# A change to a kernel

A Trainium2 kernel in raw Bass for eight cores. Each change is traced through the code before it is run; then its result is given, and at the end why.

## The inputs

From the reference program:

~~~python
D_MODEL = 2048
BATCH = 16
SEQ = 256
DEPTH = 1
DEC_BATCH = 4
DEC_SEQ = 2048
PAST_LEN = 512
GRID_W = 64
N_HEADS_A = 16
HEAD_DIM_A = 64
WIDTH_A = N_HEADS_A * HEAD_DIM_A
NA_ROWS = 8
NA_COLS = 16
N_GROUPS_B = 8
GROUP_DIM_B = 128
WIDTH_B = N_GROUPS_B * GROUP_DIM_B
CHUNK = 128
MIX_WIDTH = WIDTH_A + WIDTH_B
IN_WIDTH = 3 * WIDTH_A + 2 * WIDTH_B
D_FF = 5632
N_MOD = 9
EPS = 1e-6
Q_BLOCK = 128
NEG_INF = -1e30
def setup_inputs(seed: int = 0) -> dict:
    key = jax.random.key(seed)
    ks = jax.random.split(key, 26)
    f32 = jnp.float32
    D, L = D_MODEL, DEPTH
    def nrm(k, shape, s):
        return jax.random.normal(k, shape, f32) * s
    def gain(k, shape):
        return 1.0 + 0.01 * jax.random.normal(k, shape, f32)
    return {
        "x_prompt": nrm(ks[0], (BATCH, SEQ, D), 1.0),
        "x_sample": nrm(ks[1], (DEC_BATCH, DEC_SEQ, D), 1.0),
        "cache_k": nrm(ks[2], (DEC_BATCH, L, PAST_LEN, N_HEADS_A, HEAD_DIM_A), 1.0),
        "cache_v": nrm(ks[3], (DEC_BATCH, L, PAST_LEN, N_HEADS_A, HEAD_DIM_A), 1.0),
        "c": nrm(ks[4], (DEC_BATCH, D), 1.0),
        "c_ctx": nrm(ks[5], (D,), 1.0),
        "w_ada": nrm(ks[6], (L, D, N_MOD * D), 0.1 * D ** -0.5),
        "b_ada": nrm(ks[7], (L, N_MOD * D), 0.01),
        "ffn1_norm": gain(ks[8], (L, D)),
        "ffn1_w_gate": nrm(ks[9], (L, D, D_FF), D ** -0.5),
        "ffn1_w_up": nrm(ks[10], (L, D, D_FF), D ** -0.5),
        "ffn1_w_down": nrm(ks[11], (L, D_FF, D), D_FF ** -0.5),
        "mix_norm": gain(ks[12], (L, D)),
        "w_in": nrm(ks[13], (L, D, IN_WIDTH), D ** -0.5),
        "rpb": nrm(ks[14], (L, N_HEADS_A, 2 * NA_ROWS - 1, 2 * NA_COLS - 1), 0.1),
        "gmlp_norm": gain(ks[15], (L, WIDTH_B)),
        "w_s": nrm(ks[16], (L, N_GROUPS_B, CHUNK, CHUNK), CHUNK ** -0.5),
        "b_s": gain(ks[17], (L, N_GROUPS_B, CHUNK)),
        "out_norm_a": gain(ks[18], (L, WIDTH_A)),
        "out_norm_b": gain(ks[19], (L, WIDTH_B)),
        "w_out": nrm(ks[20], (L, MIX_WIDTH, D), MIX_WIDTH ** -0.5),
        "ffn2_norm": gain(ks[21], (L, D)),
        "ffn2_w_gate": nrm(ks[22], (L, D, D_FF), D ** -0.5),
        "ffn2_w_up": nrm(ks[23], (L, D, D_FF), D ** -0.5),
        "ffn2_w_down": nrm(ks[24], (L, D_FF, D), D_FF ** -0.5),
        "final_norm": gain(ks[25], (D,)),
    }
~~~

## The kernel

This version passes the check below. Parts that the changes do not touch are left out, as marked.

~~~python
import contextlib
import numpy as np
import concourse.bass as bass
import concourse.mybir as mybir
from concourse.bass_utils import run_bass_kernel_spmd
F32 = mybir.dt.float32
BF16 = mybir.dt.bfloat16
AF = mybir.ActivationFunctionType
ALU = mybir.AluOpType
AX = mybir.AxisListType
D = 2048
DFF = 5632
NFG = 22
# ... lines 14 to 37 left out
    def up(self, key):
        self.value += self.step
        self.at[key] = self.value
        return self.sem, self.step
# ... lines 42 to 57 left out
    def wait_ge(self, sig, key):
        value = 1 if self.first else sig.at[key]
        if self.first or self.met.get(sig, 0) < value:
            self.met[sig] = value
            self.h.wait_ge(sig.sem, value)
class Group:
    pass
def weave(main, *sides):
    state = [[gen, start, start, every, 0] for gen, start, every in sides]
    m = 0
    for _ in main:
        for s in state:
            while s[0] is not None and s[1] <= m:
                if next(s[0], "end") == "end":
                    s[0] = None
                s[4] += 1
                s[1] = s[2] + s[4] * s[3]
        m += 1
    for s in state:
        if s[0] is not None:
            for _ in s[0]:
                pass
# ... lines 80 to 82 left out
def ffn_order(nunits, lead):
    done = 0
# ... lines 85 to 133 left out
def mixin_plan(g):
# ... lines 135 to 140 left out
    def add(kind, **kw):
# ... lines 142 to 173 left out
        ev.bank = g.turn_bank % 8
# ... lines 175 to 179 left out
        elif kind in ("u", "vg"):
            free[ev.bank] = [("mx_ev_act", (ev.i, "cp"))]
        elif kind == "gs":
            free[ev.bank] = [("n_rstd", ("ms", 1, g.tiles_own.index(ev.tile)))]
# ... lines 184 to 253 left out
class Builder:
# ... lines 255 to 296 left out
    def f32(self, kb, n):
        off = int(kb * 256)
        assert off * 4 == kb * 1024 and off + n <= WORDS, (kb, n)
        return self.arena[:, off:off + n]
# ... lines 301 to 304 left out
    def bank(self, b, n=512):
        return self.ps[:, b * 512:b * 512 + n]
# ... lines 307 to 312 left out
    def site(self, name, sq, rstd, ntmp, Dn):
        z = Group()
# ... lines 315 to 320 stand in the diff
        self.ident = f32(0, 128)
        self.onesb = b16(0.5, 128)
        self.modT = f32(0.75, 288).rearrange("p (s m) -> p s m", s=2)
        self.coef = f32(1.875, 160).rearrange("p (s k c) -> p s k c", s=2, k=5)
        self.gains_t = f32(2.5, 64).rearrange("p (k c) -> p k c", k=4)
# ... lines 326 to 331 stand in the diff
        self.sq4 = [b16(H0 + 32 + 4 * k, 2048).rearrange("p (r t) -> p r t", r=4) for k in range(2)]
        self.xSH = f32(X0, 16 * 1280).rearrange("p (c t) -> p c t", c=16)
# ... lines 334 to 347 left out
        self.psq = b16(T0 + 8, 512).rearrange("p (c t) -> p c t", c=4)
        self.n2 = self.site("n2", [b16(T0 + k, 512) for k in range(4)],
# ... lines 350 to 355 stand in the diff
        g = self.GS = Group()
        g.name, g.isS, g.nsub_all, g.nts = "S", True, 10, 8
        g.tiles_all, g.tiles_own = self.sh, self.sh[:2]
        g.hsub = lambda dc, ts: hS[ts // 4][:, dc, (ts % 4) * 128:(ts % 4 + 1) * 128]
        g.n = self.n2
# ... lines 361 to 382 left out
        self.p1 = self.site("p1", None, [self.rstdP], [f32(72, 512), f32(82, 512)], D)
        self.p1.sets = (0, 0)
# ... lines 385 to 389 left out
        self.F1P.fin, self.F1P.fin_banks, self.F1P.sites = self.p2, (6,), ("p1",)
# ... lines 391 to 432 left out
        self.s2 = [self.tile("s%d" % k, 1, 512, lambda dc, k=k: self.xS2[:, dc, 512 * k:512 * k + 512],
                             lambda dc, k=k: h2[k][:, dc, :], 512 * k) for k in range(2)]
# ... lines 435 to 440 stand in the diff
        self.tp2 = self.tile("p", 0, 512, lambda dc: xP2[dc // 8][:, dc % 8, :], lambda dc: hP2[:, dc, :])
# ... lines 442 to 447 stand in the diff
        self.rstd4 = [f32(T0 + 10 + 0.125 * k, 4) for k in range(3)]
        self.fgain = f32(4, 2048)
        self.ostage = [f32(kb, 2048) for kb in [12, 20, 28] * 3 + [G0, G0 + 8, G0 + 16]]
    def ffn(self, name, which, tiles, gkb, akb, weights, gk, mode, lead):
        F = Group()
        F.name, F.which, F.tiles, F.weights, F.gk, F.mode, F.lead = name, which, tiles, weights, gk, mode, lead
        F.units = [(fg, t) for fg in range(NFG) for t in range(len(tiles))]
        F.wg = [self.b16(gkb + 4 * k, 2048).rearrange("p (c f) -> p c f", c=16) for k in range(3)]
        F.wu = [self.b16(gkb + 12 + 4 * k, 2048).rearrange("p (c f) -> p c f", c=16) for k in range(3)]
        F.wd = [self.b16(WD0 + 8 * k, 4096).rearrange("p (fc d) -> p fc d", fc=2) for k in range(2)]
        F.sg = self.f32(akb, 512)
        F.actb = [self.b16(akb + 2 + 2 * k, 1024).rearrange("p (fc t) -> p fc t", fc=2) for k in range(3)]
        F.fin = None
# ... lines 461 to 486 left out
    def sp_program(self, e):
        S = self.S
# ... lines 489 to 499 left out
        for k in range(2):
            e.wait_ge(S("n_tmp"), ("n2", "s%d" % k, 15))
            e.h.dma_start(out=self.xscr[:, :, 512 * k:512 * k + 512], in_=self.xSH[:, :, 512 * k:512 * k + 512]).then_inc(
                *S("xs_out%d" % k, True).up("all"))
        e.wait_ge(S("n_tmp"), ("n2", "s2", 15))
# ... lines 505 to 509 left out
        e.wait_ge(S("n_h"), ("n2", "s2", 15))
# ... lines 511 to 517 left out
        e.wait_ge(S("mx_mm"), ("S", g.plan[-1].i))
        for k in range(4):
            e.h.dma_start(out=self.xP1[:, 4 * k:4 * k + 4, :], in_=self.xpscr[:, 4 * k:4 * k + 4, :]).then_inc(*S("xp_in%d" % k, True).up("p1"))
# ... lines 521 to 532 left out
        for ev in g.stores:
            e.wait_ge(S("mx_ev_" + ev.st), ("P", ev.i, "st"))
# ... lines 535 to 540 left out
        e.wait_ge(S("gm_out"), ("P", 3, 1, 0))
        e.wait_ge(S("mx_mm"), ("P", g.plan[-1].i))
# ... lines 543 to 548 left out
        e.wait_ge(S("fu_mm"), ("f2", len(self.F2.units) - 3, 1))
# ... lines 550 to 560 left out
    def sp_ph(self, e, k):
        S = self.S
        if k < 2:
            e.wait_ge(S("gv_vn"), ("S", 3))
        else:
            e.wait_ge(S("n_tmp"), ("p1", "p", 2 * k - 3))
        e.h.dma_start(out=self.phst[k % 2], in_=self.xpscr[:, 2 * k:2 * k + 2, :]).then_inc(*S("ph_in%d" % (k % 2), True).up(k))
    def sp_xs(self, e, k):
        S = self.S
        e.h.dma_start(out=self.xS2[:, 2 * k:2 * k + 2, :], in_=self.xscr[:, 2 * k:2 * k + 2, :]).then_inc(*S("xs_in%d" % k, True).up("all"))
    def sp_eb(self, e, k):
        S = self.S
# ... lines 573 to 576 left out
    def sp_prompt_in(self, e):
        S = self.S
        e.wait_ge(S("n_h"), ("n1", "s2", 15))
        for k in range(9):
# ... lines 581 to 585 left out
            if k:
                ts, half = divmod(k - 1, 2)
                e.wait_ge(S("pp_ev_act"), k - 1)
                e.wait_ge(S("pp_ev_dve"), k - 1)
                e.h.dma_start(out=self.xpscr[:, half * 8:half * 8 + 8, ts * 128:(ts + 1) * 128], in_=self.pout).then_inc(*S("pp_out", True).up(k - 1))
        e.wait_ge(S("pp_out", True), 7)
    def pool_program(self, e):
        S = self.S
        F = self.F1S
# ... lines 595 to 610 left out
        for si in range(5, 20):
            self.pool_slab(e, g, si)
            if si == 5:
                e.wait_ge(S("xs_out0", True), "all")
                e.wait_ge(S("xs_out1", True), "all")
                e.wait_ge(S("n_tmp"), ("n2", "s2", 15))
                e.h.dma_start(out=g.wsT, in_=self.w_sT_s.rearrange("p (g i) -> p g i", g=8)).then_inc(*S("ws_S", True).up("all"))
        vlast = [ev.i for ev in g.plan if ev.kind == "v"][-1]
        F = self.F1P
        done = self.slab_done(g)
        e.wait_ge(S("mx_mm"), ("S", vlast))
        e.h.dma_start(out=self.cvb, in_=self.cv.rearrange("(s p) c -> p s c", p=128)).then_inc(*S("cv_in", True).up("all"))
        for which, k, slab in ((0, 0, 15), (0, 1, 15), (0, 2, 16), (1, 0, 16), (1, 1, 17), (1, 2, 17)):
            self.pool_gu(e, F, which, k, ("S", done[slab]))
        self.pool_wd(e, F, 0, ("S", done[18]))
        self.pool_wd(e, F, 1, ("S", done[19]))
        weave(self.pool_ffn(e, F, self.GP), (self.pool_prefetch(e), 312, 14))
        g = self.GP
        e.wait_ge(S("sa_pv"), NS - 1)
        e.h.dma_start(out=g.wsT, in_=self.w_sT.rearrange("p (g i) -> p g i", g=8)).then_inc(*S("ws_P", True).up("all"))
        for si in range(5, 20):
# ... lines 632 to 656 stand in the diff
    def pool_out(self, e, t):
        S = self.S
        e.wait_ge(S("fg_in", True), "all")
        for st in range(4):
            o = self.ostage[4 * t + st]
            for q in range(4):
                if YSIDE[16 * t + 4 * st + q] == "act":
# ... lines 664 to 669 stand in the diff
        done = {ev.si: ev.i for ev in g.plan if ev.last_of_slab and ev.si is not None}
        if g.isS:
            kb = [ev.i for ev in g.plan if ev.kind == "kb"][-1]
            done.update({si: kb for si in range(4)})
        else:
            done.update({0: 0, 1: 0})
        return done
    def pool_slab(self, e, g, si):
        S = self.S
        if si >= 5:
            e.wait_ge(S("mx_mm"), (g.name, self.slab_done(g)[si - 5]))
# ... lines 681 to 684 left out
    def pool_wo(self, e, j):
        S = self.S
        slot = self.wo_slot(j)
        e.h.dma_start(out=self.wo[slot], in_=self.w_out[j % 8].rearrange("p (c f) -> p c f", c=16)).then_inc(
            *S("sl_in%d" % slot, True).up(("o", j)))
    def pool_prefetch(self, e):
        S = self.S
# ... lines 692 to 697 left out
        S = self.S
# ... lines 699 to 712 left out
        S = self.S
# ... lines 714 to 720 left out
    def pool_gu(self, e, F, up, hc, after):
        S = self.S
        if after is not None:
            e.wait_ge(S("mx_mm"), after)
        dst = (F.wu if up else F.wg)[hc % 3]
        e.h.dma_start(out=dst, in_=F.weights[up][hc].rearrange("p (c f) -> p c f", c=16)).then_inc(
            *S("%s_w%s%d" % (F.name, "gu"[up], hc % 3), True).up(hc))
    def pool_wd(self, e, F, fg, after):
        S = self.S
        if after is not None:
            e.wait_ge(S("mx_mm"), after)
        e.h.dma_start(out=F.wd[fg % 2], in_=F.weights[2][fg].rearrange("p (fc d) -> p fc d", fc=2)).then_inc(
            *S("%s_wd%d" % (F.name, fg % 2), True).up(fg))
    def pool_ffn(self, e, F, nxt):
        S, f = self.S, F.name
        nt = len(F.tiles)
        for what, u, i in ffn_order(len(F.units), F.lead):
            if what == "mark":
# ... lines 739 to 744 stand in the diff
                e.wait_ge(S("fd_mm"), (f, u, 15))
                if fg + 2 < NFG:
                    self.pool_wd(e, F, fg + 2, None)
                elif nxt is not None:
                    self.pool_slab(e, nxt, fg + 2 - NFG + 3)
            elif what == "gu" and i % 16 == 15:
                for fc, up in ([(0, 0), (0, 1), (1, 0), (1, 1)] if u == 0 else [(i // 32, i // 16 % 2)]):
                    if u == 0 and i < 63:
                        continue
                    hc = 2 * fg + fc
                    if hc + 3 < 2 * NFG:
                        e.wait_ge(S("fu_mm" if up else "fg_mm"), (f, u, fc))
                        self.pool_gu(e, F, up, hc + 3, None)
    def pe_program(self, e):
        S = self.S
# ... lines 760 to 774 left out
        e.wait_ge(S("fd_acc"), ("f1s", len(self.F1S.units) - 1, 15))
        for t in range(3):
            e.wait_ge(S("n_rstd"), ("n2", "s%d" % t))
# ... lines 778 to 780 left out
        weave(self.pe_ffn(e, self.F1P), (self.pe_attn_s(e), 0, 1.75))
        e.wait_ge(S("fd_acc"), ("f1p", len(self.F1P.units) - 1, 15))
        e.wait_ge(S("n_rstd"), ("p2", "p"))
        e.wait_ge(S("n_rstd"), ("ms", 0, 0))
        e.wait_ge(S("n_rstd"), ("ms", 0, 1))
        self.pe_mixin(e, self.GP)
        self.pe_mixin_end(e, self.GP)
        weave(self.pe_mixout(e, "S", self.s2, self.ms, 0, self.s3, (2, 3)), (self.pe_attn_p(e), 0, 2.5))
        run(self.pe_mixout(e, "P", [self.tp2], self.mp, 8, self.p3, (5,)))
        e.wait_ge(S("mo_acc"), ("P", 15, 0))
# ... lines 791 to 797 stand in the diff
            for k in range(a, b):
                self.pe_ada(e, k)
            yield
    def pe_x_in(self, e, ts):
        S = self.S
        e.wait_ge(S("x_in%d" % (ts % 3), True), ts)
        for q in range(4):
            k = 4 * ts + q
            if XPREV[k] is not None:
# ... lines 807 to 811 left out
    def pe_norm1(self, e, t, groups):
        S = self.S
        e.wait_ge(S("c_ones"), "all")
        n = self.sh[t].n
        if t:
            e.wait_ge(S("n_rstd"), ("n1", "s%d" % (t - 1)))
        for gr in groups:
            e.wait_ge(S("n_sq"), ("n1", t, gr))
# ... lines 820 to 822 left out
            mm.then_inc(*S("n_sum").up(("n1", t, gr)))
    def pe_ada(self, e, a):
        S = self.S
# ... lines 826 to 828 left out
        if a in (8, 16, 24, 28, 32, 48):
            e.wait_ge(S("mod_ev"), (16 + {8: 0, 16: 4, 24: 8, 28: 12, 32: 14, 48: 16}[a], 1))
        j = ADA[a]
        for dc in range(16):
# ... lines 833 to 843 left out
    def pe_prompt_in(self, e):
        S = self.S
        for k in range(9):
# ... lines 847 to 851 left out
            if k:
                e.wait_ge(S("pp_ev_act"), k - 1)
                e.wait_ge(S("pp_ev_dve"), k - 1)
# ... lines 855 to 864 left out
    def pe_prompt_sum(self, e, k, part):
        S = self.S
        ts, half = divmod(k, 2)
        if k == 0 and part == 0:
            e.wait_ge(S("n_rstd"), ("n1", "s2"))
# ... lines 870 to 874 left out
    def pe_stat(self, e, z, t, dc, n, bank, first, stop):
        S = self.S
        k = z.at_pe
        z.at_pe += 1
# ... lines 879 to 884 stand in the diff
        z.at_pe += 1
        e.wait_ge(S("n_sq"), (z.name, t, dc))
        for st in range(4):
            mm = e.h.matmul(self.bank(4 + t % 2)[:, 4 * t + st:4 * t + st + 1], lhsT=z.sq[k % 4][:, st * 128:(st + 1) * 128],
                            rhs=self.onesb[:, 0:1], start=dc == 0 and st == 0, stop=dc == 15 and st == 3, skip_group_check=True)
        mm.then_inc(*S("n_sum").up((z.name, t, dc)))
    def pe_ffn(self, e, F):
        S, f = self.S, F.name
        units = F.units
        downs, late = [], []
        for what, u, i in ffn_order(len(units), F.lead):
            if what == "mark":
                yield
                continue
            fg, t = units[u]
            T = F.tiles[t]
            n = T.n
            if what == "gu":
# ... lines 903 to 924 left out
                continue
            k = len(downs)
            if i == 0:
                e.wait_ge(S("%s_wd%d" % (f, fg % 2), True), fg)
# ... lines 929 to 931 left out
            for fc in range(2):
                mm = e.h.matmul(self.bank(2 + k % 2, n), lhsT=F.wd[fg % 2][:, fc, i * 128:(i + 1) * 128],
                                rhs=F.actb[u % len(F.actb)][:, fc, 0:n], start=fc == 0, stop=fc == 1)
# ... lines 935 to 940 stand in the diff
        for t, i in late:
            self.pe_ffn_stat(e, F, t, i)
    def pe_ffn_stat(self, e, F, t, dc):
        S = self.S
        T = F.tiles[t]
        if F is self.F2:
# ... lines 947 to 959 stand in the diff
            if ev.kind == "kb":
                T = ev.tile
                for dc in range(16):
                    e.wait_ge(S("n_h"), (g.n.name, T.name, dc))
                    for b in range(8):
                        si = b // 2
                        if dc == 0:
                            e.wait_ge(S("sl_in%d" % si, True), (nm, si))
                            for name, key in ev.prevs[b] or []:
                                e.wait_ge(S(name), (nm,) + key)
                        mm = e.h.matmul(self.bank(b, T.n), lhsT=g.slots[si][:, dc, (b % 2) * 128:(b % 2 + 1) * 128], rhs=T.h(dc),
                                        start=dc == 0, stop=dc == 15)
                mm.then_inc(*S("mx_mm").up((nm, ev.i)))
# ... lines 973 to 975 left out
            if ev.kind == "kc":
# ... lines 977 to 982 left out
                mm.then_inc(*S("mx_mm").up((nm, ev.i)))
                continue
            for name, key in ev.prev or []:
                e.wait_ge(S(name), key if name in ("gm_add", "n_rstd") else (nm,) + key)
            if ev.kind == "gs":
                t = g.tiles_own.index(ev.tile)
                for k in range(8):
                    e.wait_ge(S("n_sq"), ("ms", 1, t, k))
                    mm = e.h.matmul(self.bank(ev.bank), lhsT=self.onesb, rhs=self.gsq[k], start=k == 0, stop=k == 7)
                mm.then_inc(*S("n_sum").up(("ms", 1, t)))
                continue
            if ev.kind == "kx":
# ... lines 995 to 998 left out
                mm.then_inc(*S("mx_mm").up((nm, ev.i)))
                continue
            if ev.kind == "ck":
# ... lines 1002 to 1005 left out
                mm.then_inc(*S("mx_mm").up((nm, ev.i)))
# ... lines 1007 to 1025 left out
            mm.then_inc(*S("mx_mm").up((nm, ev.i)))
    def pe_mixin_end(self, e, g):
        S, nm = self.S, g.name
# ... lines 1029 to 1031 left out
        S, g = self.S, self.GS
# ... lines 1033 to 1062 left out
    def pe_half_norm(self, e, z, banks):
        S = self.S
        prior = None
        for gi in range(len(z.groups) + 1):
            for k in range(8):
                if prior is not None:
                    pg, pk = prior
                    sq = z.at_pe
                    z.at_pe += 1
                    e.wait_ge(S("n_sq"), (z.name,) + z.groups[pg] + (pk,))
                    e.h.matmul(self.bank(banks[pg]), lhsT=self.onesb, rhs=z.sq[sq % 4], start=pk == 0, stop=pk == 7).then_inc(
# ... lines 1074 to 1077 left out
        S, g = self.S, self.GP
# ... lines 1079 to 1104 left out
            yield
        yield from self.pe_half_norm(e, self.mp, (4, 5))
# ... lines 1107 to 1113 stand in the diff
            j = j0 + d // 2
            e.wait_ge(S("sl_in%d" % self.wo_slot(j), True), ("o", j))
            for t, T in enumerate(tiles):
                if cnt >= 2:
                    e.wait_ge(S("mo_acc"), keys[cnt - 2])
                for mc in range(16):
# ... lines 1120 to 1124 left out
                    if mc == 15:
                        mm.then_inc(*S("mo_mm").up((nm, d, t)))
                        keys.append((nm, d, t))
# ... lines 1128 to 1140 stand in the diff
        e.wait_ge(S("fd_acc"), ("f2", len(self.F2.units) - 3 + t, 15))
        for st in range(4):
            for q in range(4):
                k = 16 * t + 4 * st + q
                if YPREV[k] is not None:
                    pt, pr = divmod(YPREV[k], 16)
                    e.wait_ge(S("y_ev_" + YSIDE[YPREV[k]]), (pt,) + divmod(pr, 4))
                if YBANKS[k] == 4:
                    e.wait_ge(S("n_rstd"), ("fin", 2))
                for r in range(4):
                    mm = e.h.transpose(self.bank(YBANKS[k])[:, r * 128:(r + 1) * 128], T.x(4 * q + r)[:, st * 128:(st + 1) * 128], self.ident)
                mm.then_inc(*S("y_mm").up((t, st, q)))
                yield
    def act_program(self, e):
        S = self.S
# ... lines 1156 to 1158 left out
        s0, s1, s2 = self.sh
# ... lines 1160 to 1173 left out
        for a, b in MOD1:
            run(self.act_apply(e, self.n1, self.sh, range(a, b)))
        weave(self.act_ffn(e, self.F1S), (self.act_prompt_in(e), 160, 30))
        self.act_mixin(e, self.GS)
        weave(self.act_ffn(e, self.F1P), (self.act_attn_s(e), 0, 1.75))
        self.act_mixin(e, self.GP)
        weave(self.act_mixout(e, "S", self.s2, self.s3), (self.act_attn_p(e), 0, 2.5))
        weave(self.act_mixout(e, "P", [self.tp2], self.p3), (self.act_apply(e, self.s3, self.s2), 0, 1.9))
        N = len(self.F2.units)
        weave(self.act_ffn(e, self.F2), (self.act_apply(e, self.p3, [self.tp2]), 0, 1.5),
              (self.act_out(e, 0), 16 * (N - 1) + 6, 0.6), (self.act_out(e, 1), 16 * N + 6, 0.7))
        run(self.act_out(e, 2))
    def act_x_in(self, e, a, b):
        S = self.S
# ... lines 1188 to 1192 left out
    def act_norm1(self, e, t, ts, groups):
        S = self.S
# ... lines 1195 to 1197 left out
        for gr in groups:
            if gr >= 2:
                e.wait_ge(S("n_sum"), ("n1", t, gr - 2))
            elif t:
                e.wait_ge(S("n_sum"), ("n1", t - 1, gr + 2))
            e.h.activation(self.sq4[gr % 2][:, :, 0:n], self.xSH[:, 4 * gr:4 * gr + 4, 512 * t:512 * t + n], AF.Square).then_inc(
                *S("n_sq").up(("n1", t, gr)))
    def act_rstd1(self, e, t):
        n = self.sh[t].n
        e.wait_ge(self.S("n_sum"), ("n1", t, 3))
        self.act_rstd(e, self.n1.rstd[t][:, 0:n], self.bank(7, n), D, ("n1", "s%d" % t))
    def act_rstd(self, e, out, sums, Dn, key):
        S = self.S
        e.h.activation(out, sums, AF.Ln, scale=1.0 / Dn, bias=self.eps_t).then_inc(*S("n_ln").up(key))
        e.wait_ge(S("n_ln"), key)
        e.h.activation(out, out, AF.Exp, scale=-0.5).then_inc(*S("n_rstd").up(key))
    def act_apply(self, e, z, tiles, chunks=range(16)):
        S = self.S
        for T in tiles:
            if z is self.p1:
                e.wait_ge(S("gm_out"), ("S", 3, 1, 1))
            for dc in chunks:
                e.wait_ge(S("n_tmp"), (z.name, T.name, dc))
                e.h.activation(T.h(dc), z.ntmp[dc % 2][:, 0:T.n], AF.Identity, bias=self.mod(T.s, z.sets[1])[:, dc:dc + 1]).then_inc(
                    *S("n_h").up((z.name, T.name, dc)))
# ... lines 1223 to 1233 stand in the diff
            e.wait_ge(S("pp_tr"), k)
            if k:
                e.wait_ge(S("pp_out", True), k - 1)
            e.h.copy(self.pout[:, 0:4, :], self.bank(5).rearrange("p (r t) -> p r t", r=4)).then_inc(*S("pp_ev_act").up(k))
            yield
            for part in range(2):
                if part:
                    e.wait_ge(S("pp_sum"), (k, 0))
                elif k:
                    e.wait_ge(S("pp_sum"), (k - 1, 1))
                e.wait_ge(S("pp_ev_dve" if part else "pp_ev_act"), k)
                e.h.activation(self.psq, self.pout[:, 4 * part:4 * part + 4, :], AF.Square).then_inc(*S("pp_sq").up((k, part)))
# ... lines 1246 to 1248 left out
    def act_ffn(self, e, F):
        S, f = self.S, F.name
        units = F.units
        prior = None
        for what, u, i in ffn_order(len(units), F.lead):
            if what == "mark":
                yield
                continue
            fg, t = units[u]
            T = F.tiles[t]
            if what == "gu":
                if (u == 0 and i == 63) or (u > 0 and i % 32 == 15):
                    for fc in (range(2) if u == 0 else [i // 32]):
                        e.wait_ge(S("fg_mm"), (f, u, fc))
                        if prior is not None:
                            e.wait_ge(S("f_act"), prior)
                        e.h.activation(F.sg[:, 0:T.n], self.bank(2 * fc if u == 0 else 0, T.n), AF.Silu if F.mode == "silu" else AF.Tanh,
                                       scale=1.0 if F.mode == "silu" else 0.5).then_inc(*S("f_silu").up((f, u, fc)))
# ... lines 1267 to 1273 stand in the diff
                    e.wait_ge(S("sa_mix"), NS - 1)
                if F is self.F1S and t == 0 and i == 0:
                    e.wait_ge(S("pp_out", True), 7)
                self.act_square(e, F.fin, (F.fin.name, T.name if F is not self.F2 else t, i), T.x(i), T.n)
        if F.fin is not None:
            self.act_ffn_rstd(e, F, len(F.tiles) - 1)
    def act_ffn_rstd(self, e, F, t):
        S = self.S
        T, z = F.tiles[t], F.fin
        if F is self.F2:
            e.wait_ge(S("n_sum"), ("fin", t, 15))
            self.act_rstd(e, self.rstd4[t], self.bank(4 + t % 2)[:, 4 * t:4 * t + 4], D, ("fin", t))
            return
        e.wait_ge(S("n_sum"), (z.name, T.name, 15))
# ... lines 1288 to 1297 left out
    def act_mixin(self, e, g):
        S, nm = self.S, g.name
        tiles = list(g.tiles_all)
# ... lines 1301 to 1303 left out
        for ev in g.plan:
            if ev.kind == "kc":
                e.wait_ge(S("mx_mm"), (nm, ev.i))
# ... lines 1307 to 1310 left out
            if ev.kind == "kb":
                e.wait_ge(S("mx_mm"), (nm, ev.i))
# ... lines 1313 to 1320 left out
            if ev.kind == "u":
                e.wait_ge(S("mx_mm"), (nm, ev.i))
                e.h.activation(g.gu[:, 2 * (ev.si - 4) + ev.cc, ev.tile.tok:ev.tile.tok + ev.tile.n], self.bank(ev.bank, ev.tile.n),
                               AF.Gelu_apprx_tanh).then_inc(*S("mx_ev_act").up((nm, ev.i, "cp")))
            elif ev.kind == "vg":
                s, ts = ev.si - 8, ev.ts
                n = s * g.nts + ts
                e.wait_ge(S("mx_mm"), (nm, ev.i))
# ... lines 1329 to 1334 left out
                e.h.activation(g.gsq[n % 2], g.gv[s % 2][:, ts, :], AF.Square).then_inc(*S("gv_sq").up((nm, s, ts)))
# ... lines 1336 to 1340 left out
            elif ev.kind == "gsq":
                t = g.tiles_own.index(ev.tile)
                if t:
                    e.wait_ge(S("n_sum"), ("ms", 1, t - 1))
                for k in range(8):
                    e.wait_ge(S("gm_out"), (nm, k // 2, k % 2, t))
                    e.h.activation(self.gsq[k], g.gu[:, k, t * 512:t * 512 + 512], AF.Square).then_inc(*S("n_sq").up(("ms", 1, t, k)))
            elif ev.kind == "gs":
                t = g.tiles_own.index(ev.tile)
                e.wait_ge(S("n_sum"), ("ms", 1, t))
# ... lines 1351 to 1354 left out
            elif ev.kind in ("q", "v", "ck", "kx") and ev.side == "act":
                e.wait_ge(S("mx_mm"), (nm, ev.i))
                dst, src = self.mix_dst(g, ev)
                e.h.copy(dst, src).then_inc(*S("mx_ev_act").up((nm, ev.i, "cp")))
# ... lines 1359 to 1365 left out
            if ev.st == "act":
                e.wait_ge(S("mx_mm"), (nm, ev.i))
# ... lines 1368 to 1372 left out
        S = self.S
# ... lines 1374 to 1385 left out
        S = self.S
# ... lines 1387 to 1410 left out
    def act_half_norm(self, e, z):
        for gi in range(len(z.groups) + 1):
            for k in range(8):
                if gi and k == 2:
                    key = (z.name,) + z.groups[gi - 1]
                    e.wait_ge(self.S("n_sum"), key + (7,))
# ... lines 1417 to 1422 left out
        S = self.S
# ... lines 1424 to 1443 left out
    def act_mixout(self, e, nm, tiles, z):
        S = self.S
        for d in range(16):
            for t, T in enumerate(tiles):
                for _ in range(3):
                    yield
                e.wait_ge(S("mo_acc"), (nm, d, t))
                self.act_square(e, z, (z.name, T.name, d), T.x(d), T.n)
                yield
        for t, T in enumerate(tiles):
            e.wait_ge(S("n_sum"), (z.name, T.name, 15))
            self.act_rstd(e, z.rstd[t], self.bank((2 + t) if nm == "S" else 5, T.n), D, (z.name, T.name))
    def act_out(self, e, t):
        S = self.S
# ... lines 1458 to 1466 left out
    def out_place(self, e, t, st):
        S = self.S
        k = 4 * t + st
        e.wait_ge(S("n_rstd"), ("fin", t))
        e.wait_ge(S("fu_mm"), ("f2", len(self.F2.units) - 2, 1))
        if 3 <= k < 9:
            e.wait_ge(S("y_out%d" % (k % 3), True), k - 3)
        if k >= 9:
            e.wait_ge(S("fu_mm"), ("f2", len(self.F2.units) - 1, 1))
    def dve_program(self, e):
        S = self.S
        e.h.memset(self.eps_t, EPS).then_inc(*S("c_eps").up("all"))
        e.h.memset(self.onesb, 1.0).then_inc(*S("c_ones").up("all"))
        s0, s1, s2 = self.sh
# ... lines 1481 to 1484 left out
        run(self.dve_apply(e, self.n1, self.sh, range(*MOD1[0])))
        for k in range(1, 5):
            self.dve_mod1(e, k)
# ... lines 1488 to 1493 stand in the diff
        weave(self.dve_mixout(e, "S", self.s2), (self.dve_attn_p(e), 0, 2.5))
        weave(self.dve_mixout(e, "P", [self.tp2]), (self.dve_apply(e, self.s3, self.s2), 0, 1.9))
        N = len(self.F2.units)
        weave(self.dve_ffn(e, self.F2), (self.dve_apply(e, self.p3, [self.tp2]), 0, 1.5),
              (self.dve_out(e, 0), 16 * (N - 1) + 6, 0.6), (self.dve_out(e, 1), 16 * N + 6, 0.7))
        run(self.dve_out(e, 2))
    def dve_x_in(self, e, a, b):
        S = self.S
# ... lines 1502 to 1506 left out
    def dve_mod1(self, e, k):
        S = self.S
# ... lines 1509 to 1511 left out
        for s in range(2):
            e.wait_ge(S("mod_ev"), (16 + a, s))
            e.h.scalar_tensor_tensor(self.coef[:, s, 0, a:b], self.mod(s, 1)[:, a:b], 1.0, self.gains_t[:, 0, a:b], ALU.add, ALU.mult).then_inc(
                *S("coef").up(("n1", k, s)))
        e.wait_ge(S("coef"), ("n1", k, 1))
    def dve_ada(self, e, j0, j1, after):
        S = self.S
        e.wait_ge(S("ada_mm"), after)
        psv = self.bank(4)[:, 0:288].rearrange("p (j s) -> p j s", s=2)
        for s in range(2):
            e.h.tensor_tensor(self.modT[:, s, j0:j1], psv[:, j0:j1, s], self.bada_t[:, j0:j1], ALU.add).then_inc(*S("mod_ev").up((j0, s)))
    def dve_ada_side(self, e):
        S = self.S
# ... lines 1525 to 1527 left out
        for s in range(2):
            e.wait_ge(S("mod_ev"), (32, s))
# ... lines 1530 to 1532 left out
    def dve_ada_rest(self, e):
        S = self.S
# ... lines 1535 to 1537 left out
        for s in range(2):
            e.wait_ge(S("mod_ev"), (48, s))
            for kk, mi, gi in ((2, 4, 1), (3, 7, 2)):
                e.h.scalar_tensor_tensor(self.coef[:, s, kk, :], self.mod(s, mi), 1.0, self.gains_t[:, gi, :], ALU.add, ALU.mult)
            e.h.tensor_scalar(self.coef[:, s, 4, :], self.mod(s, 8), 0.5, None, ALU.mult).then_inc(*S("coef").up("rest" if s else "rest0"))
        e.wait_ge(S("coef"), "rest")
        yield
    def dve_apply(self, e, z, tiles, chunks=range(16)):
        S = self.S
        for T in tiles:
            ti = int(T.name[1:] or 0) if T.name != "p" else 0
            e.wait_ge(S("n_rstd"), (z.name, T.name))
            for dc in chunks:
                if z is self.p1 and dc % 2 == 0:
                    e.wait_ge(S("ph_in%d" % (dc // 2 % 2), True), dc // 2)
                if z.count >= 2:
                    e.wait_ge(S("n_h"), z.tmps[z.count - 2])
                z.tmps.append((z.name, T.name, dc))
                z.count += 1
                e.h.scalar_tensor_tensor(z.ntmp[dc % 2][:, 0:T.n], T.x(dc), self.coef[:, T.s, z.sets[0], dc:dc + 1], z.rstd[ti][:, 0:T.n],
                                         ALU.mult, ALU.mult).then_inc(*S("n_tmp").up((z.name, T.name, dc)))
                yield
    def dve_prompt_in(self, e):
        S = self.S
        for k in range(8):
# ... lines 1563 to 1566 left out
            e.h.tensor_copy(self.pout[:, 4:8, :], self.bank(6).rearrange("p (r t) -> p r t", r=4)).then_inc(*S("pp_ev_dve").up(k))
# ... lines 1568 to 1570 left out
    def dve_ffn(self, e, F):
        S, f = self.S, F.name
# ... lines 1573 to 1575 left out
        for what, u, i in ffn_order(len(units), F.lead):
# ... lines 1577 to 1579 left out
            fg, t = units[u]
# ... lines 1581 to 1606 left out
            elif F is self.F1P:
                e.wait_ge(S("xp_in%d" % (i // 4), True), "p1")
            e.h.scalar_tensor_tensor(T.x(i), self.bank(2 + nd % 2, n), self.coef[:, T.s, F.gk, i:i + 1], T.x(i), ALU.mult, ALU.add).then_inc(
                *S("fd_acc").up((f, u, i)))
            nd += 1
    def dve_gate(self, e, F, u, fc):
        S = self.S
        n = F.tiles[F.units[u][1]].n
        e.wait_ge(S("f_silu"), (F.name, u, fc))
        e.h.scalar_tensor_tensor(F.sg[:, 0:n], F.sg[:, 0:n], 1.0, self.bank(2 * fc if u == 0 else 0, n), ALU.add, ALU.mult).then_inc(
            *S("f_s1").up((F.name, u, fc)))
    def dve_mixin(self, e, g):
        S, nm = self.S, g.name
        tiles = list(g.tiles_all)
# ... lines 1621 to 1625 left out
        for ev in g.plan:
            if ev.kind == "kc":
                e.wait_ge(S("mx_mm"), (nm, ev.i))
# ... lines 1629 to 1631 left out
            elif ev.kind == "kb":
                e.wait_ge(S("mx_mm"), (nm, ev.i))
# ... lines 1634 to 1641 left out
            elif ev.kind == "vg":
# ... lines 1643 to 1645 left out
                if s >= 2 and ts == 0:
                    e.wait_ge(S("n_rstd"), ("gv", nm, s - 2))
                e.h.tensor_reduce(g.gss[s % 2][:, 2 * ts:2 * ts + 2], g.gsq[n % 2].rearrange("p (g c) -> p g c", g=2), AX.X, ALU.add).then_inc(
# ... lines 1649 to 1651 left out
            elif ev.kind == "gm":
# ... lines 1653 to 1657 left out
                key = (nm, s, ev.gg, ev.half)
                e.h.tensor_tensor(g.gtmp[k].rearrange("p (s i) -> p s i", s=4), self.bank(ev.bank).rearrange("p (s i) -> p s i", s=4),
                                  g.bs[:, gr * 128:(gr + 1) * 128].unsqueeze(1).broadcast_to([128, 4, 128]), ALU.add).then_inc(
                    *S("gm_add").up(key))
                e.wait_ge(S("gm_add"), key)
                c0 = 512 * ev.half
                e.h.tensor_tensor(g.gu[:, gr, c0:c0 + 512], g.gtmp[k], g.gu[:, gr, c0:c0 + 512], ALU.mult).then_inc(*S("gm_out").up(key))
            elif ev.kind in ("q", "v", "ck", "kx") and ev.side == "dve":
                e.wait_ge(S("mx_mm"), (nm, ev.i))
                dst, src = self.mix_dst(g, ev)
                e.h.tensor_copy(dst, src).then_inc(*S("mx_ev_dve").up((nm, ev.i, "cp")))
# ... lines 1669 to 1677 left out
            if ev.st == "dve":
                e.wait_ge(S("mx_mm"), (nm, ev.i))
# ... lines 1680 to 1683 left out
    def dve_vn(self, e, g, s):
        S, nm = self.S, g.name
        e.wait_ge(S("n_rstd"), ("gv", nm, s))
# ... lines 1687 to 1696 left out
        S, g = self.S, self.GS
# ... lines 1698 to 1731 left out
    def dve_half(self, e, z, half, t, k, part, rstd):
        S = self.S
        e.wait_ge(S("n_rstd"), (z.name, half, t))
        part = part[:, k, t * 512:t * 512 + 512]
        e.h.scalar_tensor_tensor(part, part, self.gmix_t[:, 8 * half + k:8 * half + k + 1], rstd, ALU.mult, ALU.mult).then_inc(
            *S("n_hm").up((z.name, half, t, k)))
    def dve_attn_p(self, e):
        S, g = self.S, self.GP
# ... lines 1740 to 1748 left out
    def dve_mixout(self, e, nm, tiles):
        S = self.S
        cnt = 0
        for d in range(16):
            for t, T in enumerate(tiles):
                for _ in range(3):
                    yield
                e.wait_ge(S("mo_mm"), (nm, d, t))
                if nm == "S":
                    e.wait_ge(S("xs_in%d" % (d // 2), True), "all")
                else:
                    e.wait_ge(S("xp_in%d" % (d // 4), True), "p2")
                e.h.scalar_tensor_tensor(T.x(d), self.bank(cnt % 2, T.n), self.mod(T.s, 5)[:, d:d + 1], T.x(d), ALU.mult, ALU.add).then_inc(
                    *S("mo_acc").up((nm, d, t)))
                cnt += 1
                yield
    def dve_out(self, e, t):
        S = self.S
# ... lines 1767 to 1791 left out
    T = np.full((16, 2, 64, 20, 64), NEG, np.float32)
# ... lines 1793 to 1878 left out
~~~

## The check

Each version is built for the chip and then run in the instruction-level simulator with its race detector on. The run must end, and the outputs must be finite and agree with the reference within bounds. A version can fail by a data race, a semaphore race, a deadlock, NaN or inf, wrong values, a read of memory that it has not written, or a refusal by the build. The simulator fills memory that was never written with NaN and refuses most reads of bytes that still belong to an earlier tile.

## Change 1, to the kernel above

~~~diff
--- before.py
+++ after.py
@@ -315,6 +315,7 @@
         z.name, z.sq, z.rstd, z.ntmp, z.Dn = name, sq, rstd, ntmp, Dn
         z.at_pe = z.count = 0
         z.squares, z.tmps = [], []
+        z.pooled, z.adds = (), 0
         return z
     def layout(self):
         f32, b16 = self.f32, self.b16
@@ -326,6 +327,7 @@
         self.gmix_t = f32(2.75, 16)
         self.bada_t = f32(2.8125, 144)
         self.cvec_t = f32(3.375, 32)
+        self.ones32 = f32(2.8125, 128)
         self.scT = b16(3.5, 32)
         self.eps_t = f32(3.5625, 1)
         self.stage = [f32(kb, 2048) for kb in (WD0, WD0 + 8, G1 + 12)]
@@ -350,6 +352,7 @@
                             [f32(T0 + 4, 512), f32(T0 + 6, 512), f32(T0 + 8, 256)],
                             [f32(A0, 512), f32(A0 + 2, 512)], D)
         self.n2.sets = (2, 3)
+        self.n2.pooled = ("s0", "s1")
         self.F1S = self.ffn("f1s", 1, self.sh, G0, A0, (self.w1g, self.w1u, self.w1d), 1, "silu", 9)
         self.F1S.actb += [b16(G1 + 12 + 2 * k, 1024).rearrange("p (fc t) -> p fc t", fc=2) for k in range(6)]
         self.F1S.fin, self.F1S.fin_banks, self.F1S.sites = self.n2, (5, 6, 7), ("n1", "n1", "n1")
@@ -435,6 +438,7 @@
         self.s3 = self.site("s3", [b16(T0 + k, 512) for k in range(4)], [f32(T0 + 4, 512), f32(T0 + 6, 512)],
                             [f32(116, 512), f32(118, 512)], D)
         self.s3.sets = (3, 6)
+        self.s3.pooled = ("s0", "s1")
         xP2 = [f32(100, 4096).rearrange("p (c t) -> p c t", c=8), f32(164, 4096).rearrange("p (c t) -> p c t", c=8)]
         self.xP2 = xP2
         hP2 = b16(180, 8192).rearrange("p (c t) -> p c t", c=16)
@@ -442,6 +446,7 @@
         self.p3 = self.site("p3", [b16(T0 + k, 512) for k in range(4)], [f32(T0 + 8, 512)],
                             [f32(T0 + 4, 512), f32(T0 + 6, 512)], D)
         self.p3.sets = (3, 6)
+        self.p3.pooled = ("p",)
         self.F2 = self.ffn("f2", 2, self.s2 + [self.tp2], G0, 116, (self.w2g, self.w2u, self.w2d), 4, "silu", 1)
         self.fin = self.site("fin", [b16(T0 + k, 512) for k in range(4)], None, None, D)
         self.F2.fin, self.F2.fin_banks, self.F2.sites = self.fin, (4, 4, 4), ("s3", "s3", "p3")
@@ -632,25 +637,31 @@
             self.pool_slab(e, g, si)
         done = self.slab_done(g)
         F = self.F2
-        for j in range(15):
-            if j < 5:
-                e.wait_ge(S("mx_mm"), ("P", done[15 + j]))
-            else:
-                e.wait_ge(S("mo_mm"), self.mo_key(j - 5))
+        for j in range(5):
+            e.wait_ge(S("mx_mm"), ("P", done[15 + j]))
             self.pool_wo(e, j)
-        e.wait_ge(S("mo_mm"), self.mo_key(10))
-        self.pool_gu(e, F, 0, 0, None)
-        self.pool_gu(e, F, 0, 1, None)
-        e.wait_ge(S("mo_mm"), self.mo_key(11))
-        self.pool_gu(e, F, 1, 0, None)
-        e.wait_ge(S("mo_mm"), self.mo_key(13))
-        self.pool_wo(e, 15)
-        self.pool_gu(e, F, 1, 1, None)
-        self.pool_gu(e, F, 0, 2, None)
-        self.pool_gu(e, F, 1, 2, None)
-        e.wait_ge(S("mo_mm"), self.mo_key(15))
-        self.pool_wd(e, F, 0, None)
-        self.pool_wd(e, F, 1, None)
+        for nm, tiles, z in (("S", self.s2, self.s3), ("P", [self.tp2], self.p3)):
+            for d in range(16):
+                if d % 2:
+                    k = d // 2 if nm == "S" else 8 + d // 2
+                    e.wait_ge(S("mo_mm"), self.mo_key(k))
+                    if k < 10:
+                        self.pool_wo(e, k + 5)
+                    elif k == 10:
+                        self.pool_gu(e, F, 0, 0, None)
+                        self.pool_gu(e, F, 0, 1, None)
+                    elif k == 11:
+                        self.pool_gu(e, F, 1, 0, None)
+                    elif k == 13:
+                        self.pool_wo(e, 15)
+                        self.pool_gu(e, F, 1, 1, None)
+                        self.pool_gu(e, F, 0, 2, None)
+                        self.pool_gu(e, F, 1, 2, None)
+                    elif k == 15:
+                        self.pool_wd(e, F, 0, None)
+                        self.pool_wd(e, F, 1, None)
+                for T in tiles:
+                    self.pool_add(e, z, T.name, d, T.n)
         run(self.pool_ffn(e, F, None))
         for t in range(3):
             self.pool_out(e, t)
@@ -664,6 +675,17 @@
                     e.wait_ge(S("y_ev_act"), (t, st, q))
                     i = e.h.tensor_tensor(o[:, q * 512:(q + 1) * 512], o[:, q * 512:(q + 1) * 512], self.fgain[:, q * 512:(q + 1) * 512], ALU.mult)
             i.then_inc(*S("y_gain").up((t, st)))
+    def pool_add(self, e, z, name, dc, n):
+        S = self.S
+        if dc == 0:
+            return
+        k = z.adds % 4
+        z.adds += 1
+        e.wait_ge(S("n_sq"), (z.name, name, dc))
+        if dc > 1:
+            e.wait_ge(S("sq_add"), (z.name, name, dc - 1))
+        acc = z.rstd[self.tile_no(name)][:, 0:n]
+        e.h.tensor_tensor(acc, acc, z.sq[k][:, 0:n], ALU.add).then_inc(*S("sq_add").up((z.name, name, dc)))
     def mo_key(self, j):
         return ("S", 2 * j + 1, 1) if j < 8 else ("P", 2 * (j - 8) + 1, 0)
     def slab_done(self, g):
@@ -739,6 +761,8 @@
                 yield
                 continue
             fg, t = F.units[u]
+            if what == "dn" and fg == NFG - 1 and F is self.F1S and t < 2:
+                self.pool_add(e, F.fin, "s%d" % t, i, F.tiles[t].n)
             if t != nt - 1:
                 continue
             if what == "dn" and i == 15 and (fg + 2 < NFG or nxt is not None):
@@ -791,7 +815,7 @@
         for t in ("s0", "s1"):
             e.wait_ge(S("n_rstd"), ("s3", t))
         N = len(self.F2.units)
-        weave(self.pe_ffn(e, self.F2), (self.pe_out(e, 0), 16 * (N - 1) + 6, 0.6), (self.pe_out(e, 1), 16 * N + 6, 0.7))
+        weave(self.pe_ffn(e, self.F2), (self.pe_p3(e), 2, 1), (self.pe_out(e, 0), 16 * (N - 1) + 6, 0.6), (self.pe_out(e, 1), 16 * N + 6, 0.7))
         run(self.pe_out(e, 2))
     def pe_ada_early(self, e):
         for a, b in ((16, 24), (24, 28), (28, 32)):
@@ -879,6 +903,15 @@
         e.wait_ge(S("n_sq"), (z.name, t, dc))
         e.h.matmul(self.bank(bank, n), lhsT=self.onesb, rhs=z.sq[k % 4][:, 0:n], start=first, stop=stop).then_inc(
             *S("n_sum").up((z.name, t, dc)))
+    def pe_p3(self, e):
+        self.pe_pooled(e, self.p3, "p", 512, 5)
+        yield
+    def pe_pooled(self, e, z, name, n, bank):
+        S = self.S
+        e.wait_ge(S("c_ones32"), "all")
+        e.wait_ge(S("sq_add"), (z.name, name, 15))
+        e.h.matmul(self.bank(bank, n), lhsT=self.ones32, rhs=z.rstd[self.tile_no(name)][:, 0:n], start=True, stop=True).then_inc(
+            *S("n_sum").up((z.name, name, 15)))
     def pe_stat_out(self, e, z, t, dc):
         S = self.S
         k = z.at_pe
@@ -935,6 +968,10 @@
             downs.append((f, u, i))
             mm.then_inc(*S("fd_mm").up((f, u, i)))
             if F.fin is not None and fg == NFG - 1:
+                if F is self.F1S and t and i == (2 if t == 1 else 11):
+                    self.pe_ffn_pooled(e, F, t - 1)
+                if F is self.F1S and t < 2:
+                    continue
                 late.append((t, i))
                 if len(late) > 2:
                     self.pe_ffn_stat(e, F, *late.pop(0))
@@ -947,13 +984,13 @@
             self.pe_stat_out(e, F.fin, t, dc)
             return
         if F is self.F1S and dc == 0:
-            if t < 2:
-                e.wait_ge(S("pp_ev_act" if t == 0 else "pp_ev_dve"), 7)
-            else:
-                e.wait_ge(S("n_rstd"), ("p1", "p"))
+            e.wait_ge(S("n_rstd"), ("p1", "p"))
         if F is self.F1P and dc == 0:
             e.wait_ge(S("sa_cp"), NS - 1)
         self.pe_stat(e, F.fin, T.name, dc, T.n, F.fin_banks[t], dc == 0, dc == 15)
+    def pe_ffn_pooled(self, e, F, t):
+        e.wait_ge(self.S("pp_ev_act" if t == 0 else "pp_ev_dve"), 7)
+        self.pe_pooled(e, F.fin, F.tiles[t].name, F.tiles[t].n, F.fin_banks[t])
     def pe_mixin(self, e, g):
         S, nm = self.S, g.name
         for ev in g.plan:
@@ -1107,7 +1144,7 @@
     def pe_mixout(self, e, nm, tiles, zin, j0, z, banks):
         S = self.S
         cnt = 0
-        keys, late = [], []
+        keys = []
         if nm == "P":
             e.wait_ge(S("mo_acc"), ("S", 15, 1))
         for d in range(16):
@@ -1128,13 +1165,10 @@
                     if mc % 4 == 3 and mc < 15:
                         yield
                 cnt += 1
-                late.append((T, t, d))
-                if len(late) > 1:
-                    T1, t1, d1 = late.pop(0)
-                    self.pe_stat(e, z, T1.name, d1, T1.n, banks[t1], d1 == 0, d1 == 15)
+                if nm == "P" and d == 2:
+                    for k in range(2):
+                        self.pe_pooled(e, self.s3, "s%d" % k, 512, 2 + k)
                 yield
-        for T1, t1, d1 in late:
-            self.pe_stat(e, z, T1.name, d1, T1.n, banks[t1], d1 == 0, d1 == 15)
     def pe_out(self, e, t):
         S = self.S
         T = self.F2.tiles[t]
@@ -1223,11 +1257,17 @@
                 yield
     def act_square(self, e, z, key, src, n):
         S = self.S
+        if key[1] in z.pooled and key[2] == 0:
+            e.h.activation(z.rstd[self.tile_no(key[1])][:, 0:n], src, AF.Square).then_inc(*S("n_sq").up(key))
+            return
         k = len(z.squares)
         if k >= 4:
-            e.wait_ge(S("n_sum"), z.squares[k - 4])
+            before = z.squares[k - 4]
+            e.wait_ge(S("sq_add" if before[1] in z.pooled else "n_sum"), before)
         z.squares.append(key)
         e.h.activation(z.sq[k % 4][:, 0:n], src, AF.Square).then_inc(*S("n_sq").up(key))
+    def tile_no(self, name):
+        return 0 if name == "p" else int(name[1:])
     def act_prompt_in(self, e):
         S = self.S
         for k in range(8):
@@ -1267,7 +1307,7 @@
                         prior = (f, u, fc)
                 continue
             if F.fin is not None and fg == NFG - 1:
-                if t and i == 5:
+                if t and i == (14 if F is self.F1S and t == 2 else 5):
                     self.act_ffn_rstd(e, F, t - 1)
                 e.wait_ge(S("fd_acc"), (f, u, i))
                 if F is self.F1P and i == 0:
@@ -1488,6 +1528,8 @@
             run(self.dve_apply(e, self.n1, self.sh, range(*MOD1[k])))
         weave(self.dve_ffn(e, self.F1S), (self.dve_ada_side(e), 24, 7),
               (self.dve_ada_rest(e), 150, 8.25), (self.dve_prompt_in(e), 160, 30))
+        e.wait_ge(S("mod_ev"), (48, 1))
+        e.h.memset(self.ones32, 1.0).then_inc(*S("c_ones32").up("all"))
         self.dve_mixin(e, self.GS)
         weave(self.dve_ffn(e, self.F1P), (self.dve_attn_s(e), 0, 1.75))
         self.dve_mixin(e, self.GP)
~~~

### Trace

1. The hunks, in order.
 - `site` gains `z.pooled` and `z.adds`.
 - `ones32 = f32(2.8125, 128)` is laid at the offset of `bada_t = f32(2.8125, 144)`.
 - `n2` and `s3` pool tiles `s0`, `s1`; `p3` pools `p`.
 - `pool_program`: the `wo`, gate, up and down prefetches are reshaped around `pool_add` calls for `s3` and `p3`.
 - `pool_add` is new: fp32 `z.rstd` plus bf16 `z.sq[k]`, with semaphore `sq_add`. `pool_ffn` calls it for F1S, tiles 0 and 1, last fg.
 - PE: `pe_p3`, `pe_pooled` (banks 5, 6, 2, 3) and `pe_ffn_pooled` are new. Per-chunk statistics go away for pooled tiles.
 - ACT: `act_square` writes chunk 0 into `rstd`, and the ring wait may be on `sq_add`. The `act_ffn_rstd` call for F1S tile 1 moves to i = 14.
 - DVE: `memset(self.ones32, 1.0)` with `c_ones32`, after the F1S `weave`.

2. Bytes of `ones32`. 128 words are 0.5 KiB, so it spans 2.8125 to 3.3125. `bada_t` spans 2.8125 to 3.375. The printed reader of `bada_t` is `dve_ada`, whose result increments `mod_ev`. Key (48, 1) belongs to `dve_ada_rest`, a side of the weave that has just run out. The line `e.wait_ge(S("mod_ev"), (48, 1))` stands before the memset, so the overlay is ordered against that last bias read.

3. Arithmetic in `pool_add` for `n2`, `s0`. At dc = 0 it returns. At dc = 1, k = 0: it waits `n_sq` at ("n2","s0",1), and ACT's earlier increment of that semaphore for dc 0 stands after the write of `rstd[0]`. It then adds `sq[0]`. At dc = 2, k = 1, it also waits `sq_add` for dc 1. At dc = 15, k = 14 % 4 = 2. ACT puts chunk 1 in ring slot 0 because chunk 0 never enters `z.squares`; chunk 15 is square number 14, slot 2. The two counts agree. Both operands are SBUF, which Pool may reach. The waits on `sq_add` also order accumulator writes between Pool's cores, which the Trainium skill's GPSIMD page says program order alone does not do.

4. Ring reuse by ACT. The fifth square of `s0` (dc 5, k = 4) waits on `z.squares[0]` = dc 1 through `sq_add`, since `s0` is in `pooled`. Pool's add of dc 1 was the reader of slot 0. That overwrite is covered, and the wait is on a Pool instruction that needs only `n_sq`.

5. Who supplies `c_ones32`, and when is it first needed? The printed writer is one line in `dve_program`, placed after
 `weave(self.dve_ffn(e, self.F1S), ...)`.
 `weave` drains its main generator, then every side, before it returns. So the memset is emitted on the DVE queue behind every instruction of `dve_ffn(F1S)`.
 The first consumer is in `pe_ffn` for F1S. There are 66 units; the last fg holds u = 63 (t = 0), 64 (t = 1) and 65 (t = 2). After the down matmul of u = 64, i = 2 comes
 `if F is self.F1S and t and i == (2 if t == 1 else 11): self.pe_ffn_pooled(e, F, t - 1)`.
 That calls `pe_pooled`, whose first wait is `e.wait_ge(S("c_ones32"), "all")`.

6. Can DVE reach the memset while PE stands there? PE has issued downs through (f1s, 64, 2). Still to come on PE are (f1s, 64, 3) to (f1s, 64, 15) and all sixteen of u = 65. For each of these, `dve_ffn` has
 `scalar_tensor_tensor(T.x(i), self.bank(2 + nd % 2, n), ...)` incrementing `fd_acc` at (f, u, i),
 which consumes the PSUM bank that the matmul with `fd_mm` at the same key fills. The lines just above that instruction are left out, so DVE's wait on `fd_mm` is not visible. Without some such wait, though, the DVE read of banks 2 and 3 would have nothing ordering it after PE's write, and the kernel before the change could not pass a race detector. DVE therefore stops at (f1s, 64, 3) until PE issues that matmul.

7. The cycle, stated in counts. PE needs `c_ones32` ≥ 1. The only increment is the memset. The memset needs DVE to pass 13 + 16 = 29 more accumulations. The first of these needs the down matmul (64, 3), which is behind PE's wait. PE's sequencer cannot skip the wait: the reorder that the Trainium skill grants TensorE is only LDWEIGHTS pulled ahead, with matmuls in program order. No other printed line raises `c_ones32`. Could the first build pass matter, with `value = 1 if self.first`? It only relaxes values to 1, and here the true value is also 1, so the wait is unmet either way.

8. Remaining places: the statistics of `s2` in `n2`. ACT has 15 + 15 = 30 squares in the ring before `s2`, so its dc 0 (not pooled) goes to slot 30 % 4 = 2. `pe_stat` uses `k = z.at_pe`, which now starts at 0, because `s0` and `s1` no longer pass through it. PE would read `sq[0]` while the fresh square sits in `sq[2]`. Every `s2` statistic would take another chunk's slot, and overwrites would no longer be ordered against the true reader. This is a second fault, but it lies behind the wait of step 5: the `s2` stats come in u = 65 or later.

9. Moved waits for banks 5 and 6. The old `pp_ev_act` / `pp_ev_dve` waits at 7 move into `pe_ffn_pooled`, before the matmul into `F.fin_banks[t]`. The wait on `n_rstd` ("p1","p") stays for the third tile. These are kept.

10. `s3` and `p3`. `s3` pools both its tiles and `p3` its only one, so no `pe_stat` mixing arises there. In `pool_program`, odd d gives k = 0 to 7 for S and 8 to 15 for P: k < 10 loads `wo` 5 to 14, k = 13 loads 15, and the gate and up loads keep their keys 10, 11 and 13. The `wd` loads keep key 15. The prefetch waits survive.

11. Weighing. The ring mismatch of step 8 would give a race or wrong values, but execution must first pass the F1S downs of tile 1. There PE waits for a memset queued behind DVE work that only PE can feed, on every schedule. The forecast is a deadlock in the last feed-forward group of the first FFN.

Verdict before the run: it deadlocks (chance of passing: 2 in 100).

### Result

The version deadlocked.

~~~text
DeadlockException: Deadlock detected!
simulate(): machine quiescent with 5 timeline(s) still parked — deadlock:
  Core 0: DVE waits for PE, PE waits for DVE.
  Core 0: DVE is stuck at I-34882 (EventSemaphore, just before kernel.py:1651): fd_mm (Sem132) is 1027 and must be >= 1028. PE I-10591 (Matmult, kernel.py:966) would add 1, but comes 9 instructions after I-10582, where PE is stuck; 1436 more instructions would add to it.
  Core 0: PE is stuck at I-10582 (EventSemaphore, just before kernel.py:913): c_ones32 (Sem141) is 0 and must be >= 1. DVE I-34975 (Memset, kernel.py:1532) would add 1, but comes 93 instructions after I-34882, where DVE is stuck.
  Core 0: ACT is stuck at I-28597 (EventSemaphore, just before kernel.py:1268): fd_acc (Sem133) is 1027 and must be >= 1028. DVE I-34884 (TensorScalarPtr, kernel.py:1651) would add 1, but comes 2 instructions after I-34882, where DVE is stuck; 1436 more instructions would add to it.
  Core 0: PL is stuck at I-41625 (EventSemaphore, just before kernel.py:688): n_sq (Sem115) is 31 and must be >= 32. ACT I-28599 (Activation, kernel.py:1268) would add 1, but comes 2 instructions after I-28597, where ACT is stuck; 188 more instructions would add to it.
  Core 0: SP is stuck at I-42446 (EventSemaphore, just before kernel.py:507): n_tmp (Sem197) is 48 and must be >= 64. DVE I-34977 (TensorScalarPtr, kernel.py:1599) would add 1, but comes 95 instructions after I-34882, where DVE is stuck; 127 more instructions would add to it.
~~~

## Trying a fix

Steps 5 to 7 hold: c_ones32 is 0 because Memset I-34975 follows DVE's fd_mm wait for 1028, key (64, 3). A repair needs the memset in dve_ada_rest. Step 8's slot offset and the same cycle at pe_mixout's d == 2, against DVE's n_rstd wait, need mending too.

~~~diff
--- before.py
+++ after.py
@@ -972,4 +972,5 @@
                     self.pe_ffn_pooled(e, F, t - 1)
                 if F is self.F1S and t < 2:
+                    F.fin.at_pe += i > 0
                     continue
                 late.append((t, i))
@@ -1166,5 +1167,5 @@
                         yield
                 cnt += 1
-                if nm == "P" and d == 2:
+                if nm == "P" and d == 1:
                     for k in range(2):
                         self.pe_pooled(e, self.s3, "s%d" % k, 512, 2 + k)
@@ -1529,6 +1530,4 @@
         weave(self.dve_ffn(e, self.F1S), (self.dve_ada_side(e), 24, 7),
               (self.dve_ada_rest(e), 150, 8.25), (self.dve_prompt_in(e), 160, 30))
-        e.wait_ge(S("mod_ev"), (48, 1))
-        e.h.memset(self.ones32, 1.0).then_inc(*S("c_ones32").up("all"))
         self.dve_mixin(e, self.GS)
         weave(self.dve_ffn(e, self.F1P), (self.dve_attn_s(e), 0, 1.75))
@@ -1584,4 +1583,5 @@
             e.h.tensor_scalar(self.coef[:, s, 4, :], self.mod(s, 8), 0.5, None, ALU.mult).then_inc(*S("coef").up("rest" if s else "rest0"))
         e.wait_ge(S("coef"), "rest")
+        e.h.memset(self.ones32, 1.0).then_inc(*S("c_ones32").up("all"))
         yield
     def dve_apply(self, e, z, tiles, chunks=range(16)):
~~~

The memset follows both mod_ev waits at 48, likely after the last bias read, and dve_ada_rest likely ends before unit 64. PE skips 30 ring slots, so s2 starts at slot 2 as ACT does. At d == 1 PE has met no mo_acc wait of P, so DVE's n_rstd wait for s3 is fed. The main risks are earlier writes to rstd over storage whose users are left out, and how z.adds is reset; a pass is somewhat likelier than not. Chance of passing: 66 in 100.

The patched version passed the check.

The run confirms that the four hunks together pass; the patched version was not run on a chip. No run tested the `at_pe` or `d == 1` hunk alone, so the need for each rests on the code. The patch cures the fault and keeps all the pooling. That `dve_ada_rest` ends before unit 64 was a guess at left-out lines, which the pass supports. The memset did not have to go in `dve_ada_rest`: any place on DVE's queue after the last read of `bada_t` and before the wait for `fd_mm` (64, 3) breaks the first cycle. By the code, starting DVE's `s3` side only after its first "P" accumulation, which comes after three yields of `dve_mixout`, would also break the second cycle.

## Why change 1 failed

The deciding rule comes from the code and the message: no engine passes its own wait, so a producer must not be queued behind a wait that needs work which the consumer's engine issues after its own wait. Before the change the statistics used `onesb`, whose memset stands near the start of `dve_program`. A chip would hang too: by the Trainium skill's TensorE page only LDWEIGHTS are pulled ahead, matmuls keep order.

The trace in hindsight. Steps 5 to 7 decided it, and they hold. Step 6 rested on a left-out `fd_mm` wait; the message prints it.

Step 8's slot fault follows from the code and was not run. The patched version advances `at_pe` by 30 before `s2`.

Step 10 missed a second deadlock, also not run: `dve_apply` for `s3`, started at 0, waits `n_rstd` before DVE's first "P" accumulation. The `s3` sums came only after PE's d = 2, which waits `mo_acc` ("P", 0, 0). In the patched version they come after d = 1, where PE has waited only for `mo_acc` ("S", 15, 1).

To carry over. When a constant's initialisation is added to an in-order engine program, find its first consumer and check that the producer's queue ahead of it needs nothing, directly or through another engine, that the consumer's engine issues after that wait. Do the same for a statistic moved later than a woven side that waits on it.
